# A change to a kernel

A Trainium2 kernel in Tile. Each change is traced through the code before it is run; then its result is given, and at the end why.

## The inputs

From the reference program:

~~~python
D_MODEL = 2048
BATCH = 1
SEQ = 256
DEPTH = 1
MEM_LEN = 256
CHUNK = 64
RET_HEADS = 4
RET_DK = 256
RET_DV = 256
GLA_HEADS = 4
GLA_DK = 128
GLA_DV = 256
GLA_LOWRANK = 16
GLA_TAU = 16.0
MIX_WIDTH = RET_HEADS * RET_DV + GLA_HEADS * GLA_DV
ROPE_BASE = 10000.0
MEM_HEADS = 4
MEM_HEAD_DIM = D_MODEL // MEM_HEADS
N_GROUPS = 4
EXPERTS_PER_GROUP = 8
N_EXPERTS = N_GROUPS * EXPERTS_PER_GROUP
EXPERT_FF = 512
FINE_TOP_K = 2
MOE_BLOCK = 128
LN_EPS = 1e-5
DEEPNORM_ALPHA = (2 * DEPTH) ** 0.25
DEEPNORM_BETA = (8 * DEPTH) ** -0.25
IN_SIZES = (RET_HEADS * RET_DK, RET_HEADS * RET_DK, RET_HEADS * RET_DV, RET_HEADS * RET_DV,
            GLA_HEADS * GLA_DK, GLA_HEADS * GLA_DK, GLA_HEADS * GLA_DV, GLA_HEADS * GLA_DV,
            GLA_LOWRANK)
IN_WIDTH = sum(IN_SIZES)
kernel_name = "hymba_retnet_gla_hmoe_deepnorm"
_drawn_inputs = setup_inputs
def setup_inputs(seed: int = 0) -> dict:
    key = jax.random.key(seed)
    ks = jax.random.split(key, 26)
    nrm = jax.random.normal
    L, D = DEPTH, D_MODEL
    offset = jax.random.randint(ks[2], (BATCH, 1), 0, 1024, dtype=jnp.int32)
    positions = offset + jnp.arange(SEQ, dtype=jnp.int32)[None, :]
    return {
        "x": nrm(ks[0], (BATCH, SEQ, D), jnp.float32),
        "mem": nrm(ks[1], (BATCH, MEM_LEN, D), jnp.float32),
        "positions": positions,
        "w_in": nrm(ks[3], (L, D, IN_WIDTH)) * D ** -0.5,
        "w_gla_a2": nrm(ks[4], (L, GLA_LOWRANK, GLA_HEADS * GLA_DK)) * GLA_LOWRANK ** -0.5,
        "b_gla_a": 0.1 * nrm(ks[5], (L, GLA_HEADS * GLA_DK)),
        "g_gla_norm": 1.0 + 0.02 * nrm(ks[6], (L, GLA_DV)),
        "w_mix_out": nrm(ks[7], (L, MIX_WIDTH, D)) * MIX_WIDTH ** -0.5 * DEEPNORM_BETA,
        "ln1_g": 1.0 + 0.02 * nrm(ks[8], (L, D)),
        "ln1_b": 0.02 * nrm(ks[9], (L, D)),
        "w_mq": nrm(ks[10], (L, D, D)) * D ** -0.5,
        "w_mk": nrm(ks[11], (L, D, D)) * D ** -0.5,
        "w_mv": nrm(ks[12], (L, D, D)) * D ** -0.5,
        "w_mo": nrm(ks[13], (L, D, D)) * D ** -0.5 * DEEPNORM_BETA,
        "ln2_g": 1.0 + 0.02 * nrm(ks[14], (L, D)),
        "ln2_b": 0.02 * nrm(ks[15], (L, D)),
        "w_route_group": nrm(ks[16], (L, D, N_GROUPS)) * D ** -0.5,
        "b_route_group": 0.01 * nrm(ks[17], (L, N_GROUPS)),
        "w_route_expert": nrm(ks[18], (L, D, N_EXPERTS)) * D ** -0.5,
        "b_route_expert": 0.01 * nrm(ks[19], (L, N_GROUPS, EXPERTS_PER_GROUP)),
        "w_exp_gate": nrm(ks[20], (L, N_EXPERTS, D, EXPERT_FF)) * D ** -0.5,
        "w_exp_up": nrm(ks[21], (L, N_EXPERTS, D, EXPERT_FF)) * D ** -0.5,
        "w_exp_down": nrm(ks[22], (L, N_EXPERTS, EXPERT_FF, D)) * EXPERT_FF ** -0.5 * DEEPNORM_BETA,
        "ln3_g": 1.0 + 0.02 * nrm(ks[23], (L, D)),
        "ln3_b": 0.02 * nrm(ks[24], (L, D)),
    }
def setup_inputs(seed=0):
    import zlib
    import numpy as np
    out = dict(_drawn_inputs(seed))
    spreads = {}
    factors = {'b_gla_a': 4.42,
     'g_gla_norm': 8.0,
     'b_route_group': 26.7,
     'b_route_expert': 13.577,
     'ln3_g': 8.314,
     'ln3_b': 8.186}
    for name, (base, spread) in spreads.items():
        noise = np.random.default_rng([zlib.crc32(name.encode()), seed]).standard_normal(out[name].shape)
        drawn = base * np.exp(spread * noise) if base else spread * noise
        out[name] = __import__('jax').numpy.asarray(drawn.astype(out[name].dtype))
    for name, factor in factors.items():
        out[name] = (out[name] * factor).astype(out[name].dtype)
    return out
~~~

## The kernel

This version passes the check below. Parts that the changes do not touch are left out, as marked.

~~~python
import math
from contextlib import ExitStack
import numpy as np
import concourse.bass as bass
import concourse.tile as tile
from concourse import mybir
from concourse.bass import ds
from concourse._compat import with_exitstack
F32 = mybir.dt.float32
F32R = mybir.dt.float32r
BF16 = mybir.dt.bfloat16
I32 = mybir.dt.int32
# ... lines 13 to 20 left out
NE = 32
FF = 512
CAP = 32
FIRST = 32
NU = 17
# ... lines 26 to 39 left out
def layer(ctx: ExitStack, tc: tile.TileContext, a, out):
    nc = tc.nc
    pe, act, dve, pool, sp = nc.tensor, nc.scalar, nc.vector, nc.gpsimd, nc.sync
    cp = ctx.enter_context(tc.tile_pool(name="cp", bufs=1))
    edge = ctx.enter_context(tc.tile_pool(name="edge", bufs=1, side="right"))
    edge.tile([128, 248], F32, name="edge")
    up = ctx.enter_context(tc.tile_pool(name="up", bufs=NU))
    hp_ = tc.alloc_tile_pool(name="hp", bufs=NH, side="right")
    sm = ctx.enter_context(tc.tile_pool(name="sm", bufs=2))
    ps = ctx.enter_context(tc.tile_pool(name="ps", bufs=4, space=PSUM))
    ctx.enter_context(tc.manual_schedule())
    def unit(shape, dt=F32, name="u"):
        return up.tile(shape, dt, name=name, tag="u")
    def half(shape, dt=F32, name="h"):
        return hp_.tile(shape, dt, name=name, tag="h")
    def s1(name, shape=(128, T), dt=F32):
        return sm.tile(list(shape), dt, name=name, tag="s1", bufs=6)
    def s2(name, shape=(128, 2, T), dt=F32):
        return sm.tile(list(shape), dt, name=name, tag="s2", bufs=9)
# ... lines 59 to 62 left out
    mm = pe.matmul
# ... lines 64 to 67 left out
    st_ = dict(loaded=0, split=0, ahead=1, raw=0)
    def dense_piece(w, c0, nk, ncol, k0):
        ap = a["w_dense"][len(pieces)].rearrange("p (k f) -> p k f", k=nk)
        specs.append((w, c0, nk, ncol, k0))
        def load():
            t = half([128, nk, ncol], name="wr")
            sp.dma_start(out=t, in_=ap)
            return t
        pieces.append((load, nk, ncol))
# ... lines 77 to 80 left out
    def pump():
        while st_["loaded"] < len(pieces) and st_["loaded"] - st_["split"] < st_["raw"]:
# ... lines 83 to 92 left out
    def xpump(n=1000):
        while n and xs["loaded"] < len(xpieces):
            _, kind, c = xpieces[xs["loaded"]]
            if xs[kind] + c > lim[kind]:
                break
# ... lines 98 to 107 left out
    def ensure_split(n):
        while st_["split"] < min(n, len(pieces)):
            i = st_["split"]
# ... lines 111 to 119 left out
            st_["split"] += 1
# ... lines 121 to 125 left out
    bgq = []
# ... lines 127 to 140 left out
    def step():
        a = step1(bgq)
        return step1(bgq2) or a
    def drain(gens=None):
        if gens is None:
            while bgq or bgq2:
                assert step(), "background stuck"
        else:
            for g in gens:
                for r in g:
                    assert r is not False
    def l1_block(ids, xT, evac, nbg=1):
        accs = [acc_ps() for _ in range(2)]
        for q, i in enumerate(ids):
            hi, lo = get_split(i)
            for kc in range(2):
                K = 2 * q + kc
                xt = xT[K // 4][:, K % 4]
                for t in range(2):
                    xh, xl = xt[:, 0, t * 128:(t + 1) * 128], xt[:, 1, t * 128:(t + 1) * 128]
                    mm(accs[t], xh, hi[:, kc], start=(K == 0), stop=False)
                    mm(accs[t], xh, lo[:, kc], start=False, stop=False)
                    mm(accs[t], xl, hi[:, kc], start=False, stop=(K == 15))
# ... lines 164 to 166 left out
    def l2_block(ids, xT, evac, nbg=1, pre=None):
        accs = [acc_ps() for _ in range(2)]
        for q, i in enumerate(ids):
# ... lines 170 to 172 left out
            for kc in range(4):
                K = q * 4 + kc
                xt = xT[K // 4][:, K % 4]
                for f in range(2):
                    wh, wl = hi[:, kc, f * 128:(f + 1) * 128], lo[:, kc, f * 128:(f + 1) * 128]
                    full = accs[f].rearrange("p (a b) -> p a b", a=2)
                    if K < 15:
                        mm(full, wh, xt, start=(K == 0), stop=False)
                        mm(accs[f][:, :T], wl, xt[:, 0], start=False, stop=False)
                    else:
                        mm(accs[f][:, :T], wl, xt[:, 0], start=False, stop=False)
                        mm(full, wh, xt, start=False, stop=True)
            for _ in range(nbg):
                step()
        evac(accs)
    def l2_sum(dst, acc, scale=None):
        t = s1("l2t")
        if scale is None:
            act.activation(t, acc[:, T:], AF.Copy)
            dve.tensor_tensor(dst, acc[:, :T], t, op=OP.add)
        else:
            act.activation(t, acc[:, T:], AF.Copy, scale=scale)
            dve.scalar_tensor_tensor(dst, acc[:, :T], scale, t, op0=OP.mult, op1=OP.add)
    def l1_ids(w, c0):
        return [dense_piece(w, c0, 2, 512, 2 * q) for q in range(8)]
# ... lines 198 to 204 stand in the diff
    ij = cB[:, 1536:1792]
    causal = cB[:, 1792:2048]
    ustr = cp.tile([128, 128], BF16, name="ustr")
    pool.iota(ij, pattern=[[1, T]], base=0, channel_multiplier=-1, allow_small_or_imprecise_dtypes=True)
    dve.tensor_scalar(ident, ij[:, :128], 0.0, None, op0=OP.is_equal)
    dve.tensor_scalar(ustr, ij[:, :128], 0.0, None, op0=OP.is_gt)
    warm = aux_ps([128, 128])
    for _ in range(6):
        mm(warm, ident, ident, start=True, stop=True)
    eps_t = cp.tile([128, 1], F32, name="eps_t")
    pool.memset(eps_t, EPS)
    ones = cp.tile([128, 128], F32, name="ones")
    pool.memset(ones, 1.0)
    pi = cp.tile([128, 2, 32], I32, name="pi")
    pool.iota(pi[:, 0], pattern=[[1, 32]], base=0, channel_multiplier=0)
    pool.iota(pi[:, 1], pattern=[[0, 32]], base=0, channel_multiplier=1)
    RQ, RK, RV, RG, GQ, GK, GV, GG = 0, 1024, 2048, 3072, 4096, 4608, 5120, 6144
    ids = {}
    for h in range(2):
        ids["gq", h] = l2_ids(w_in, GQ + 256 * h)
        ids["gk", h] = l2_ids(w_in, GK + 256 * h)
# ... lines 226 to 254 left out
    def make_T(src, dst, affine=None):
        for q in range(8):
            p = aux_ps([128, 2, T])
            for k in range(2):
                kc = 2 * q + k
                for t in range(2):
                    pe.transpose(p[:, k, t * 128:(t + 1) * 128], src(t, kc), ident)
# ... lines 262 to 265 left out
            else:
                g, b = affine
                f = s2("fT")
                for k in range(2):
                    kc = 2 * q + k
                    act.activation(f[:, k], p[:, k], AF.Identity, scale=g[:, kc:kc + 1], bias=b[:, kc:kc + 1])
# ... lines 272 to 274 left out
    def split_T(name):
        return [unit([128, 4, 2, T], F32R, name=f"{name}{i}") for i in range(4)]
    xT = split_T("xT")
    def split_x(dst, src):
        act.activation(dst[:, :, 0], src, AF.Copy)
        dve.tensor_tensor(dst[:, :, 1], src, dst[:, :, 0].bitcast(F32), op=OP.subtract)
    xraw = []
    def load_x(q):
        t = half([128, 4, T], name="xr4")
        sp.dma_start(out=t, in_=a["x_T"][:, 4 * q:4 * q + 4])
        xraw.append(t)
    def first(q):
        for k in ((0, 1) if q == 0 else (q + 1,)):
            if k < 4:
                load_x(k)
                load_one()
        for k in ((0, 1) if q == 0 else (q + 1,)):
            if k < 4:
                for c in (0, 2):
                    split_x(xT[k][:, c:c + 2], xraw[k][:, c:c + 2])
                ensure_split(k + 1)
        if q == 2:
            st_["raw"], st_["ahead"] = 2, 3
            pump()
    cA = unit([128, D], name="cA")
    pos_i = cA[:, 0:T].bitcast(I32)
    gnb = cA[:, T:2 * T]
    wgl = cA[:, 512:1024].rearrange("p (k f) -> p k f", k=16)
    wa2 = cA[:, 1024:1536]
# ... lines 304 to 311 stand in the diff
    pool.memset(wr, 0.0)
    pool.memset(br, -1e30)
    def bg_small():
        sp.dma_start(out=wgl[:, :, :16], in_=a["w_gl"])
        yield True
        for j in range(4):
            sp.dma_start(out=wa2[32 * j:32 * j + 16], in_=a["w_gla_a2"][0])
        sp.dma_start(out=bga, in_=bcast_rows(a["b_gla_a"][0], 512))
        yield True
        sp.dma_start(out=pos_i, in_=bcast_rows(a["positions"][0], T))
        sp.dma_start(out=invf, in_=a["inv_freq"])
# ... lines 323 to 331 stand in the diff
        sp.dma_start(out=br[:, 32:36], in_=bcast_rows(a["b_route_group"][0], 4))
# ... lines 333 to 338 stand in the diff
        xo = s1("xo", (128, 2, 32), I32)
        xf = s1("xf", (128, 3, 32))
        dve.tensor_scalar(xo[:, 0], pi[:, 1], 31, None, op0=OP.bitwise_and)
        dve.tensor_tensor(xo[:, 1], pi[:, 0], xo[:, 0], op=OP.bitwise_xor)
        dve.tensor_copy(xf[:, 0:2], xo)
        dve.tensor_copy(xf[:, 2], pi[:, 0])
        dve.tensor_tensor(xf[:, 2], xf[:, 2], xf[:, 0], op=OP.is_ge)
        dve.tensor_copy(ymask[:, 0], xf[:, 2])
        dve.tensor_tensor(xf[:, 1], xf[:, 1], xf[:, 2], op=OP.mult)
        for l in range(5):
            dve.tensor_scalar(ymask[:, 1 + l], xf[:, 1], float(2 ** l), None, op0=OP.is_ge)
        yield True
        yield from need("small")
        ang = s1("ang")
        nn = s1("nn")
        dve.tensor_copy(ang, pos_i)
        dve.tensor_scalar(ang, ang, invf, None, op0=OP.mult)
        MAGIC = 12582912.0
        dve.tensor_scalar(nn, ang, float(np.float32(1.0 / (2 * math.pi))), MAGIC, op0=OP.mult, op1=OP.add)
        dve.tensor_scalar(nn, nn, MAGIC, None, op0=OP.subtract)
        c1 = 6.28125
        r = 2 * math.pi - c1
        c2 = float(np.float32(math.floor(r * 2 ** 21) / 2 ** 21))
        c3 = float(np.float32(r - c2))
# ... lines 363 to 377 left out
        for h in range(4):
            lg = float(np.log1p(-np.exp2(np.float32(-5.0 - h))).astype(np.float32))
# ... lines 380 to 385 left out
    gqk = unit([128, 2, 4, T], name="gqk")
    vt, mixed = [], []
    rstat = cp.tile([128, 2, 4, 2], F32, name="rstat")
    gss = cp.tile([128, 2, 4], F32, name="gss")
    rrs = cp.tile([128, 2, 8], F32, name="rrs")
    def bg_gla():
        yield from need("consts")
        pg = aux_ps([128, 512])
        for k in range(4):
            for j in range(4):
                K = 4 * j + k
                mm(pg[32 * j:32 * j + 32].rearrange("p (a b) -> p a b", a=2), wgl[:, K],
                   xT[K // 4][:, K % 4].bitcast(F32), start=(k == 0), stop=(k == 3))
        glr = s1("glr")
        l2_sum(glr, pg)
        yield True
        yield True
        lx = unit([128, 2, 2, 512], name="lx")
# ... lines 404 to 417 left out
        gbE = unit([128, 2, 4, T], name="gbE")
# ... lines 419 to 429 left out
        Sa = unit([128, 3, 4, 128], name="Sa")
        S = [Sa[:, c] for c in range(3)]
        QK = [unit([128, 2, 4, T], name=f"QK{i}") for i in range(2)]
# ... lines 433 to 504 left out
        if not mixed:
            mixed.extend(unit([128, D], name=f"mixed{t}") for t in range(2))
# ... lines 507 to 524 left out
        g2 = sm.tile([128, 2, 4], F32, name="g2", bufs=1)
# ... lines 526 to 545 left out
    def bg_ret(h):
# ... lines 547 to 564 left out
        for t in range(2):
            st = sm.tile([128, 6], F32, name="st", bufs=2)
# ... lines 567 to 570 left out
        if h == 3:
            r2 = sm.tile([128, 2, 4], F32, name="r2", bufs=1)
# ... lines 573 to 608 left out
    bgq2.append(bg_small())
    bgq.append(bg_consts())
    bgq.append(bg_gla())
    for h in range(4):
        bgq.append(bg_ret(h))
# ... lines 614 to 617 left out
    vt.extend(unit([128, D], name=f"vt{t}") for t in range(2))
# ... lines 619 to 629 left out
    mtok = [unit([128, 8, T], name=f"mtok{t}") for t in range(2)]
    for t in range(2):
        sp.dma_start(out=mtok[t], in_=a["mem_T"][:, 8 * t:8 * t + 8])
# ... lines 633 to 639 left out
    bgq.append(bg_memT())
    for b in range(2):
        l1_block(ids["gg", b], xT, ev_gate(1024 + 512 * b, True))
    drain()
    kT = [unit([128, 8, T], name=f"kT{i}") for i in range(2)]
    mT = split_T("mT")
    def bg_mT():
        lnr = s1("lnr", (64, 128))
        for i, n in enumerate(("ln1_g", "ln1_b", "ln2_g", "ln2_b")):
            sp.dma_start(out=lnr[16 * i:16 * i + 16], in_=a[n].rearrange("l (k p) -> (l k) p", p=128))
# ... lines 650 to 653 left out
        act.activation(lnT, pl, AF.Copy)
        yield True
    bgq.append(bg_mT())
# ... lines 657 to 664 left out
    drain()
    vm = [unit([128, D], name=f"vm{t}") for t in range(2)]
# ... lines 667 to 673 left out
    h1 = [unit([128, D], name=f"h1_{t}") for t in range(2)]
    lnst = cp.tile([128, 2, 8, 6], F32, name="lnst")
    lnmv = cp.tile([128, 2, 2], F32, name="lnmv")
    lnrs = cp.tile([128, 2, 2], F32, name="lnrs")
    def load_res(b):
        xr = unit([128, 2, 1024], name="xr")
        sp.dma_start(out=xr, in_=x2.rearrange("(t p) d -> p t d", p=128)[:, :, 1024 * b:1024 * b + 1024])
# ... lines 681 to 694 left out
    nb1 = cp.tile([128, 2], F32, name="nb1")
# ... lines 696 to 706 left out
    def bg_h1T():
        yield True
        yield True
        yield from make_T(rows(h1), h1T, affine=(lnT[:, 0:16], lnT[:, 16:32]))
        flags.add("h1T")
    wrg = wr
    gsum = cp.tile([128, 2, NR], F32, name="gsum")
    def bg_router_consts():
        t = s1("wrs", (128, 3, NR))
        for i in range(2):
            w = s2("wrb", (128, 8, NR))
            dve.tensor_tensor(w, wr[:, 8 * i:8 * i + 8], lnT[:, 48 + 8 * i:56 + 8 * i, None].to_broadcast([128, 8, NR]),
                              op=OP.mult)
            dve.tensor_reduce(t[:, 1 + i], w.rearrange("p k f -> p f k"), axis=AX.X, op=OP.add)
        dve.tensor_tensor(t[:, 1], t[:, 1], t[:, 2], op=OP.add)
        yield True
        dve.tensor_tensor(wrg, wr, lnT[:, 32:48, None].to_broadcast([128, 16, NR]), op=OP.mult)
        dve.tensor_reduce(t[:, 0], wrg.rearrange("p k f -> p f k"), axis=AX.X, op=OP.add)
# ... lines 725 to 731 left out
    assert not bgq and not bgq2
    bgq.append(bg_h1T())
    bgq2.append(bg_router_consts())
    l1_block(ids["mv", 3], memT, ev_vm(3))
    def bg_affine(h, g1, b1):
        yield from need("h1T")
        for c in range(4):
            s = slice(c * 512, (c + 1) * 512)
            gt, bt = s2("lng", (128, 512)), s2("lnb", (128, 512))
            sp.dma_start(out=gt, in_=bcast_rows(g1, 512, c * 512))
            sp.dma_start(out=bt, in_=bcast_rows(b1, 512, c * 512))
# ... lines 743 to 766 left out
    def bg_att(h):
# ... lines 768 to 779 left out
        mx = sm.tile([128, 4, 2], F32, name="mx", bufs=2)
        dve.tensor_reduce(mx[:, 0], p, axis=AX.X, op=OP.max)
# ... lines 782 to 801 left out
        oT[h] = unit([128, 4, 2, T], F32R, name="oT")
# ... lines 803 to 816 left out
    def split_unit(src, his, los, shape, name):
        hi, lo = (unit(shape, F32R, name=name + x) for x in "HL")
        his.append(hi)
        los.append(lo)
        f = [x.rearrange("p a b -> p (a b)") if len(shape) == 3 else x for x in (src, hi, lo)]
# ... lines 822 to 837 left out
    bgq2.append(bg_kv())
    bgq2.append(bg_affine(h1, a["ln1_g"][0], a["ln1_b"][0]))
    st_["ahead"] = 2
    for b in range(8):
        l2_block(ids["mq", b], h1T, ev_q(b))
        if b % 2:
            bgq.append(bg_att(b // 2))
    att = list(bgq)
    rt = ctx.enter_context(tc.tile_pool(name="rt", bufs=1))
# ... lines 847 to 850 left out
    io4 = r([4, CAP], "io4")
    io1 = io4[:, 0]
    pool.iota(io4, pattern=[[0, 4], [1, CAP]], base=1, channel_multiplier=0, allow_small_or_imprecise_dtypes=True)
# ... lines 854 to 856 left out
    for i, n in enumerate(("ln2_g", "ln2_b", "ln3_g", "ln3_b")):
        sp.dma_start(out=lnrow[16 * i:16 * i + 16], in_=a[n].rearrange("l (k p) -> (l k) p", p=128))
    lga = cp.tile([128, 2, NR], F32, name="lga")
    pr_ = []
    def bg_router(c0, n):
        hts = []
        for q in range(0, n, 2):
# ... lines 864 to 873 left out
            hts.append(ht)
# ... lines 875 to 877 left out
            for k in range(n):
                mm(p[:, t], hts[k // 2][:, k % 2, t * 128:(t + 1) * 128], wrg[:, c0 + k],
                   start=(k == 0), stop=(k == n - 1))
        if c0:
            dve.tensor_tensor(lga, lga, p, op=OP.add)
        else:
            dve.tensor_copy(lga, p)
        yield True
    def mo_evac(t, c0, n, acc):
        d = h1[t][:, c0:c0 + n]
        dve.scalar_tensor_tensor(d, d, ALPHA, acc, op0=OP.mult, op1=OP.add)
    def mo_stats(t, c0, n):
        for c in range(c0, c0 + n, 256):
            dve.bn_stats(lnst[:, t, c // 256], h1[t][:, c:c + 256])
    par = []
    def bg_mo(c0, n, accs):
        for t in range(2):
            mo_evac(t, c0, n, accs[t])
            mo_stats(t, c0, n)
        yield True
# ... lines 898 to 915 stand in the diff
    def dn_rows(e):
        return wd[e].rearrange("(p k) f -> p k f", k=4)
    def dn_piece(e, k, c0, n, kind):
        def load():
            src = dn_rows(e)[:, k, c0:c0 + n]
            if kind == "s":
                ts = [s2("dn", (128, 512)) for _ in range(n // 512)]
                for i, t in enumerate(ts):
                    sp.dma_start(out=t, in_=src[:, 512 * i:512 * i + 512])
                return ts
            t = (unit if kind == "u" else half)([128, n], name="dn")
            sp.dma_start(out=t, in_=src)
            return [t[:, c:c + 512] for c in range(0, n, 512)]
        return xpiece(load, kind, n // 512 if kind == "s" else 1)
    def dn_pair(e, i):
        def load():
            t = pairs[0].tile([128, 2, D], F32, name="dp", tag="p")
            sp.dma_start(out=t, in_=dn_rows(e)[:, 2 * i:2 * i + 2])
            return [t[:, k, c:c + 512] for k in range(2) for c in range(0, D, 512)]
        return xpiece(load, "p", 1)
    def dn_cols(c0, n):
        def load():
            t = unit([128, 4, n], name="dn")
            sp.dma_start(out=t, in_=a["w_last"][:, 4 * c0:4 * c0 + 4 * n].rearrange("p (k f) -> p k f", k=4))
# ... lines 940 to 942 left out
    for e in range(NE):
        gu = [gu_piece(e, q, split=(e == 1 and q >= 8 - NSPLIT)) for q in range(len(early) if e == 1 else 0, 8)]
        if e == NE - 1:
# ... lines 946 to 952 left out
        else:
            dn = [dn_piece(e, 0, 0, D, "u")]
            for n, (k, c) in enumerate((k, c) for k in range(1, 4) for c in range(2)):
                if n == 5:
                    early = [gu_piece(1, q) for q in range(2)]
                dn.append(dn_piece(e, k, 1024 * c, 1024, "h" if n < 4 else "s"))
        eids[e] = gu, dn
    lim["u"] = NU - 10
    nstep = 0
    def mo_step():
# ... lines 963 to 968 left out
        if not bgq:
# ... lines 970 to 973 left out
    def mo_piece(i, b, h, kp):
        hi, lo = get_split(i)
        for kc in range(2):
            xt = oT[h][:, 2 * kp + kc]
            K = 4 * h + 2 * kp + kc
            for t in range(2):
                xh, xl = xt[:, 0, t * 128:(t + 1) * 128], xt[:, 1, t * 128:(t + 1) * 128]
                mm(accs[b][t], xh, hi[:, kc], start=(K == 0), stop=False)
                mm(accs[b][t], xh, lo[:, kc], start=False, stop=False)
                mm(accs[b][t], xl, hi[:, kc], start=False, stop=(K == 15))
# ... lines 984 to 988 left out
    drain(bgq)
    bgq.clear()
    lim.update(u=NU - 6, h=4, s=4)
    assert "affine" in flags
    for b in range(3):
# ... lines 994 to 996 left out
        par.append(bg_mo(512 * b, 512, accs[b]))
    pa = {b: [(aux_ps if b == 6 else acc_ps)([128, 256]) for _ in range(2)] for b in (6, 7)}
    for n, (b, q) in enumerate(MOQ):
        hi, lo = get_split(ids["mo", b][q])
        for kc in range(4):
            K = 4 * q + kc
            xt = oT[q][:, kc]
            for t in range(2):
                xh, xl = xt[:, 0, t * 128:(t + 1) * 128], xt[:, 1, t * 128:(t + 1) * 128]
                mm(pa[b][t], xh, hi[:, kc], start=(K == 0), stop=False)
                mm(pa[b][t], xh, lo[:, kc], start=False, stop=False)
                mm(pa[b][t], xl, hi[:, kc], start=False, stop=(K == 15))
# ... lines 1009 to 1014 left out
        if (b, q) == (6, 3):
            par.append(bg_mo(1536, 256, pa[6]))
# ... lines 1017 to 1021 left out
    drain()
    assert not any(next(g, False) for g in par)
    h2 = h1
# ... lines 1025 to 1027 left out
    for t in range(2):
        p = acc_ps([128, 2, 128])
        for k in range(2):
            pe.transpose(p[:, k], h2[t][:, (14 + k) * 128:(15 + k) * 128], ident)
        ht = s1("hTl", (128, 2, 128))
        act.activation(ht, p, AF.Copy)
        hts.append(ht)
# ... lines 1035 to 1053 left out
    pool.tensor_scalar(h2[1][:, 1280:], h2[1][:, 1280:], lnmv[:, 1, 0:1], lnrs[:, 1, 1:2],
                       op0=OP.subtract, op1=OP.mult)
    act.activation(h2[0], h2[0], AF.Identity, scale=lnrs[:, 0, 1:2], bias=nb[:, 0:1])
    act.activation(h2[1][:, :1280], h2[1][:, :1280], AF.Identity, scale=lnrs[:, 1, 1:2], bias=nb[:, 1:2])
# ... lines 1058 to 1064 left out
    def first_max(src, oh, nm):
        m, k = r([2, 5], nm + "m"), r([2, 5], nm + "k")
        dve.tensor_reduce(m, src, axis=AX.X, op=OP.max)
        dve.tensor_tensor(oh, src, bc(m[:, :, :, None], R5), op=OP.is_equal)
        dve.tensor_tensor(oh, oh, bc(desc[:, None, None, :], R5), op=OP.mult)
        dve.tensor_reduce(k, oh, axis=AX.X, op=OP.max)
        dve.tensor_tensor(oh, oh, bc(k[:, :, :, None], R5), op=OP.is_equal)
        return m
    o1, o2, rest = r(R5, "o1"), r(R5, "o2"), s1("rest", [128] + R5)
    m1 = first_max(lg, o1, "f1")
    dve.scalar_tensor_tensor(rest, o1, -3e38, lg, op0=OP.mult, op1=OP.add)
    m2 = first_max(rest, o2, "f2")
    a8 = r([2, 4, 8], "a8")
    dve.tensor_tensor(a8, o1[:, :, 0:4], o2[:, :, 0:4], op=OP.add)
    grp = bc(o1[:, :, 4, 0:4, None], [2, 4, 8])
    A = rt.tile([128, 2, NE], BF16, name="A")
    dve.tensor_tensor(A.rearrange("p t (g e) -> p t g e", g=4), a8, grp, op=OP.mult)
    prk = aux_ps([128, 2, NE])
    mm(prk[:, 0], ustr, A[:, 0], start=True, stop=True)
    mm(prk[:, 1], ones_b, A[:, 0], start=True, stop=False)
    mm(prk[:, 1], ustr, A[:, 1], start=False, stop=True)
    for _ in range(4):
        mm(warm[:, :128], ident, ident, start=True, stop=True)
    rk1 = r([2, NE], "rk1")
    dve.scalar_tensor_tensor(rk1, prk, 1.0, A, op0=OP.add, op1=OP.mult)
    def onehot(dst, e0, n):
        dve.tensor_tensor(dst, bc(io1[:, None, None, :], [2, n, CAP]),
# ... lines 1092 to 1103 stand in the diff
        m = 4 if e0 else 2
        for q in range(16 // m):
# ... lines 1106 to 1112 stand in the diff
                    act.activation(t_[:, kc], p[:, k], AF.Identity, scale=ln2g[:, kc:kc + 1], bias=ln2b[:, kc:kc + 1])
                else:
                    dve.tensor_scalar(t_[:, kc], p[:, k], ln2g[:, kc:kc + 1], ln2b[:, kc:kc + 1],
                                      op0=OP.mult, op1=OP.add)
            yield True
    first = gather(*batches[0])
    for _ in range(3):
        next(first)
    W = r([2, NE], "W")
    cmx, thr, nov = r([1], "cmx"), r([8], "thr"), r([1], "nov")
    nit = rt.tile([128, 1], I32, name="nit")
    cur = r([2], "cur")
    ioe = r([NE], "ioe")
    pool.iota(thr, pattern=[[CAP, 8]], base=FIRST, channel_multiplier=0, allow_small_or_imprecise_dtypes=True)
    pool.memset(cur[:, 0:1], 0.0)
    pool.memset(cur[:, 1:2], float(FIRST))
    pool.iota(ioe, pattern=[[1, NE]], base=0, channel_multiplier=0, allow_small_or_imprecise_dtypes=True)
    def bg_gates():
        ex = s1("ex", (128, 2, 5, 9))
        dve.tensor_tensor(ex[:, :, :, 0:8], lg, bc(m1[:, :, :, None], R5), op=OP.subtract)
        dve.tensor_tensor(ex[:, :, :, 8], m2, m1, op=OP.subtract)
        act.activation(ex, ex, AF.Exp)
        act.activation(nb, nb, AF.Silu)
        p1, p2, den = r([2, 5], "p1"), r([2, 5], "p2"), r([2, 5], "den")
        dve.tensor_reduce(p1, ex[:, :, :, 0:8], axis=AX.X, op=OP.add)
        dve.reciprocal(p1, p1)
        dve.tensor_tensor(p2, ex[:, :, :, 8], p1, op=OP.mult)
        dve.tensor_tensor(den, p1, p2, op=OP.add)
        dve.reciprocal(den, den)
        dve.tensor_tensor(den, den, bc(p1[:, :, 4:5], [2, 5]), op=OP.mult)
        dve.tensor_tensor(p1, p1, den, op=OP.mult)
        dve.tensor_tensor(p2, p2, den, op=OP.mult)
        dve.tensor_tensor(o1[:, :, 0:4], o1[:, :, 0:4], bc(p1[:, :, 0:4, None], [2, 4, 8]), op=OP.mult)
        dve.tensor_tensor(o2[:, :, 0:4], o2[:, :, 0:4], bc(p2[:, :, 0:4, None], [2, 4, 8]), op=OP.mult)
        dve.tensor_tensor(a8, o1[:, :, 0:4], o2[:, :, 0:4], op=OP.add)
        dve.tensor_tensor(W.rearrange("p t (g e) -> p t g e", g=4), a8, grp, op=OP.mult)
        pct = aux_ps([128, NE])
        mm(pct, ones_b, A[:, 0], start=True, stop=False)
        mm(pct, ones_b, A[:, 1], start=False, stop=True)
        dve.tensor_reduce(cmx, pct, axis=AX.X, op=OP.max)
        dve.tensor_scalar(thr, thr, cmx, None, op0=OP.is_lt)
        dve.tensor_reduce(nov, thr, axis=AX.X, op=OP.add)
        dve.tensor_scalar(nit, nov, float(NE), None, op0=OP.mult)
        yield True
    def overflow():
        n = nc.values_load(nit[0:1, 0:1], min_val=0, max_val=8 * NE,
                           skip_runtime_bounds_check_because="a sum of eight comparisons times NE")
        with tc.If(n > 0):
            with tc.For_i(0, n, 1) as i:
                e = i % NE
                ot = s1("ot")
                sel, rs, ws, ge = (ot[:, 0:32], ot[:, 32:34].rearrange("p (a b) -> p a b", b=1),
                                   ot[:, 34:36].rearrange("p (a b) -> p a b", b=1), ot[:, 36:37])
                jk, oP, oG = (ot[:, 64 * i:64 * i + 64].rearrange("p (a b) -> p a b", a=2) for i in (1, 2, 3))
                dve.tensor_scalar(sel, ioe, cur[:, 0:1], None, op0=OP.is_equal)
                for dst, src in ((rs, rk1), (ws, W)):
                    dve.tensor_tensor(jk, src, bc(sel[:, None, :], [2, NE]), op=OP.mult)
                    dve.tensor_reduce(dst, jk, axis=AX.X, op=OP.add)
                dve.tensor_scalar(rs, rs, cur[:, 1:2], None, op0=OP.subtract)
                for t in range(2):
                    dve.tensor_scalar(oP[:, t], ov1, rs[:, t], None, op0=OP.is_equal)
                    dve.tensor_scalar(oG[:, t], oP[:, t], ws[:, t], None, op0=OP.mult)
                dve.tensor_scalar(cur[:, 0:1], cur[:, 0:1], 1.0, None, op0=OP.add)
                dve.tensor_scalar(ge, cur[:, 0:1], float(NE), None, op0=OP.is_ge)
                for k, v in ((0, -float(NE)), (1, float(CAP))):
                    dve.scalar_tensor_tensor(cur[:, k:k + 1], ge, v, cur[:, k:k + 1], op0=OP.mult, op1=OP.add)
# ... lines 1179 to 1185 stand in the diff
                                      op0=OP.mult, op1=OP.add)
                pt = aux_ps([CAP, T])
                for t in range(2):
                    pe.transpose(pt[:, t * 128:(t + 1) * 128], oG[:, t], ident)
                oGT = s1("oGT", (CAP, T))
# ... lines 1191 to 1199 stand in the diff
                hh = sm.tile([128, 128], F32, name="ehh", tag="e", bufs=1)
                act.activation(hh, pgu[0], AF.Silu)
# ... lines 1202 to 1208 stand in the diff
                    for j in range(4):
                        w = s2("ow", (128, 512))
                        pool.dma_start(out=w, in_=wd[ds(e, 1)].rearrange("o (k p) f -> p (o k) f", p=128)[:, k, 512 * j:512 * j + 512])
                        mm(py[32 * j:32 * j + 32], hht[:, 32 * k:32 * k + 32], w, start=(k == 0), stop=(k == 3))
                oys = [s2("oy", (CAP, 512)) for _ in range(4)]
                for j in range(4):
                    act.activation(oys[j], py[32 * j:32 * j + 32], AF.Copy)
                for t in range(2):
                    for c in range(4):
                        p = aux_ps([128, 512])
                        mm(p, oGT[:, t * 128:(t + 1) * 128], oys[c], start=True, stop=True)
                        d = fo[t][:, c * 512:(c + 1) * 512]
                        dve.tensor_tensor(d, d, p, op=OP.add)
    ov1 = r([CAP], "ov1")
    pool.iota(ov1, pattern=[[1, CAP]], base=1, channel_multiplier=0, allow_small_or_imprecise_dtypes=True)
    fo = []
    def row_bcast(i, c):
        p = aux_ps([128, 512])
        for k in range(4):
            r0 = 16 * i + 4 * c + k
            mm(p[:, k * 128:(k + 1) * 128], ident[:64, r0:r0 + 1].to_broadcast([64, 128]), lnrow, start=True, stop=True)
        return p
    def bg_resid():
        fo.extend(unit([128, D], name=f"fo{t}") for t in range(2))
        for c in range(4):
            sl = slice(c * 512, c * 512 + 512)
            g, b = row_bcast(0, c), row_bcast(1, c)
            for t in range(2):
                dve.scalar_tensor_tensor(fo[t][:, sl], h2[t][:, sl], ALPHA, g, op0=OP.mult, op1=OP.mult)
# ... lines 1238 to 1240 left out
    def bg_gb3():
        gb3.extend(unit([128, D], name=n) for n in ("g3", "b3"))
        raw, r3 = unit([6, D], name="raw3"), unit([6, D], F32R, name="row3")
        gb3.append(r3)
        for i, k, n in ((0, 4, "ln3_g"), (4, 2, "ln3_b")):
            sp.dma_start(out=raw[i:i + k], in_=bcast_rows(a[n][0], D, parts=k))
# ... lines 1247 to 1252 left out
        hi = unit([6, D], F32R, name="hi3")
# ... lines 1254 to 1262 left out
    def slots(es):
        n = len(es)
        P = s1("Pg", (128, 2, 4, CAP))
        for t in range(2):
            for i in range(n):
                dst, io = (P[:, t], io4) if n == 1 else (P[:, t, i], io1)
                dve.tensor_scalar(dst, io, rk1[:, t, es[i]:es[i] + 1], W[:, t, es[i]:es[i] + 1],
                                  op0=OP.is_equal, op1=OP.mult)
        yield True
        m = 128 if n == 1 else 32 * n
        p = aux_ps([128, T])
        for t in range(2):
            pe.transpose(p[:m, t * 128:(t + 1) * 128], P[:, t].rearrange("p a b -> p (a b)")[:, :m], ident)
        g = GT[es] = s1("GT")
        act.activation(g[:m], p[:m], AF.Copy)
        yield True
    def combine(es):
        yield from slots(es)
        m = 32 * len(es)
        y = ys.pop(es[0] // GB)
        for t in range(2):
            for c in range(4):
                p = aux_ps([128, 512])
                mm(p, GT[es][:m, t * 128:(t + 1) * 128], y[:m, c * 512:(c + 1) * 512], start=True, stop=True)
                d = fo[t][:, c * 512:(c + 1) * 512]
                dve.tensor_tensor(d, d, p, op=OP.add)
# ... lines 1289 to 1296 stand in the diff
            step()
        if e == LAST:
            bgq.append(slots((LAST,)))
        if e == 2:
            lim["u"] = U1
        if e == LAST - 4:
            lim["u"] = U2
        if e == 3:
            bgq.append(bg_resid())
        if e == 5 and OVERFLOW:
# ... lines 1307 to 1316 stand in the diff
            if q % 2 == 0:
                wup, wgate = xtake(gu_ids[q]), xtake(gu_ids[q + 1])
            for k in range(2 * (q % 2), 2 * (q % 2) + 2):
                kc = 4 * (q // 2) + k
                for j in range(4):
                    w = (wup if j < 2 else wgate)[k].rearrange("p (f c) -> p f c", c=4)
                    mm(pg[32 * j:32 * j + 32].rearrange("p (f c) -> p f c", c=2), xe[e][:, kc],
                       w[:, :, 2 * (j % 2):2 * (j % 2) + 2],
                       start=(kc == 0), stop=(kc == 15))
            if e or q > 3:
                step()
            if e == LAST and q < 4:
                step()
        if e == 0:
            lim["u"] = NU - 5
        if e == 1:
            hp_.release()
# ... lines 1334 to 1339 stand in the diff
        step()
# ... lines 1341 to 1354 stand in the diff
                n += 1
        if e % GB == 0:
            ys[e // GB] = unit([128, D], name="ys")
        for j in range(4):
            act.activation(ys[e // GB][32 * (e % GB):32 * (e % GB) + 32, 512 * j:512 * j + 512],
                           py[32 * j:32 * j + 32], AF.Copy)
        if e % GB == GB - 1:
# ... lines 1362 to 1367 stand in the diff
    nbr = s1("nbr", (128, 2, 6))
    pool.memset(nbr, 1.0)
    def down(i):
        c0, n = LASTC[i]
        py = acc_ps([128, n])
        k = 0
        for w in xtake(dn_ids[i]):
            mm(py[32 * k:32 * k + 32], hht[:, 32 * k:32 * k + 32], w, start=True, stop=True)
            k += 1
        yq[i] = s2("ys", (128, n))
        act.activation(yq[i], py, AF.Copy)
    def finish(i):
        c0, n = LASTC[i]
        sl = slice(c0, c0 + n)
        for t in range(2):
            p = aux_ps([128, n])
            mm(p, GT[(LAST,)][:, t * 128:(t + 1) * 128], yq[i], start=True, stop=True)
            dve.tensor_tensor(fo[t][:, sl], fo[t][:, sl], p, op=OP.add)
        for t in range(2):
            for c in range(c0, c0 + n, 256):
# ... lines 1388 to 1407 left out
        pe.transpose(pn[:, t * 128:(t + 1) * 128], nbr[:, t], ident)
    act.activation(nbT, pn, AF.Copy)
    def store(t, sl):
        sp.dma_start(out=out[0, t * 128:(t + 1) * 128, sl], in_=fo[t][:, sl])
    sl = slice(1536, D)
    d = fo[1][:, sl]
    act.activation(d, d, AF.Identity, scale=lnrs[:, 1, 1:2], bias=nb[:, 1:2])
    pool.tensor_tensor(d, d, g3[:, sl], op=OP.mult)
    pool.tensor_tensor(d, d, b3[:, sl], op=OP.add)
    d = fo[0][:, sl]
    dve.scalar_tensor_tensor(d, d, lnmv[:, 0, 0:1], g3[:, sl], op0=OP.subtract, op1=OP.mult)
    dve.scalar_tensor_tensor(d, d, lnrs[:, 0, 1:2], b3[:, sl], op0=OP.mult, op1=OP.add)
    store(0, sl)
    for i, (t, c) in enumerate((t, c) for t in range(2) for c in range(3)):
        sl = slice(c * 512, (c + 1) * 512)
        p = acc_ps()
        mm(p, nbT[:, t * 128:(t + 1) * 128], row3[:, sl], start=True, stop=True)
        dve.scalar_tensor_tensor(fo[t][:, sl], fo[t][:, sl], lnrs[:, t, 1:2], p, op0=OP.mult, op1=OP.add)
        store(t, sl)
        if i == 1:
# ... lines 1428 to 1434 stand in the diff
    f = np.float32(10000.0) ** (-np.arange(half, dtype=np.float32) / np.float32(half))
    return {"inv_freq": f.astype(np.float32).reshape(128, 1)}
# ... lines 1437 to 1448 stand in the diff
    import concourse.bacc as bacc
    from concourse.bass_utils import run_bass_kernel_spmd
    nc = bacc.Bacc("TRN2", target_bir_lowering=False, num_devices=1, dynamic_dma_scratch_size=2048)
    arrays, aps = {}, {}
    inputs = {n: np.asarray(v) for n, v in inputs.items()}
    feed = {n: np.ascontiguousarray(inputs[n]) for n in _INS}
    feed.update(_consts())
    feed.update({n: np.ascontiguousarray(v) for n, v in _layout(inputs).items()})
    for n, v in feed.items():
        arrays[f"in_{n}"] = v
        aps[n] = nc.dram_tensor(f"in_{n}", v.shape, mybir.dt.from_np(v.dtype), kind="ExternalInput").ap()
    out = nc.dram_tensor("out_0", (1, T, D), F32, kind="ExternalOutput").ap()
    with tile.TileContext(nc) as tc:
        specs = layer(tc, aps, out)
    assert len(specs) == ND
    for i, (w, c0, nk, n, k0) in enumerate(specs):
        feed["w_dense"][i] = _rows(inputs[w][0], c0, n, k0, nk)
    r = run_bass_kernel_spmd(nc, [arrays], core_ids=[0])
    return r.results[0]["out_0"]
~~~

## The check

Each version is built for the chip and then run in the instruction-level simulator with its race detector on. The run must end, and the outputs must be finite and agree with the reference within bounds. A version can fail by a data race, a semaphore race, a deadlock, NaN or inf, wrong values, a read of memory that it has not written, or a refusal by the build. The simulator fills memory that was never written with NaN and refuses most reads of bytes that still belong to an earlier tile. Tile gives a tile its slot at its first write; tiles of one tag take their slots in the order in which the code first writes them, while other ready work may be reordered; a deadlock over slots is found when the kernel is built.

## Change 1, to the kernel above

~~~diff
--- before.py
+++ after.py
@@ -198,7 +198,7 @@
     def l2_ids(w, c0):
         return [dense_piece(w, c0, 4, 256, 4 * q) for q in range(4)]
     ident = cp.tile([128, 128], F32, name="ident")
-    cp.tile([128, 216], F32, name="fill")
+    cp.tile([128, 248], F32, name="fill")
     cB = unit([128, D], name="cB")
     sincos = cB[:, 0:512].rearrange("p (a b) -> p a b", a=2)
     Dm = cB[:, 512:1536].rearrange("p (h n) -> p h n", h=4)
@@ -304,8 +304,6 @@
     bga = cA[:, 1536:2048]
     pool.memset(cA[:, 512:1536], 0.0)
     invf = cp.tile([128, 1], F32, name="invf")
-    ln2g = cp.tile([128, 16], F32, name="ln2g")
-    ln2b = cp.tile([128, 16], F32, name="ln2b")
     NR = 40
     wr = cp.tile([128, 16, NR], F32, name="wr")
     br = cp.tile([128, NR], F32, name="br")
@@ -323,9 +321,6 @@
         sp.dma_start(out=gnb, in_=bcast_rows(a["g_gla_norm"][0], 256))
         flags.add("small")
         yield True
-        sp.dma_start(out=ln2g, in_=a["ln2_g"].rearrange("l (p k) -> (l p) k", k=16))
-        sp.dma_start(out=ln2b, in_=a["ln2_b"].rearrange("l (p k) -> (l p) k", k=16))
-        yield True
         sp.dma_start(out=wr[:, :, 32:36], in_=a["w_route_group"][0].rearrange("(k p) f -> p k f", p=128))
         sp.dma_start(out=wr[:, :, 0:32], in_=a["w_route_expert"][0].rearrange("(k p) f -> p k f", p=128))
         yield True
@@ -333,6 +328,7 @@
         sp.dma_start(out=br[:, 0:32], in_=bcast_rows(a["b_route_expert"][0].rearrange("g e -> (g e)"), 32))
         yield True
     lnT = cp.tile([128, 64], F32, name="lnT")
+    ln2g, ln2b = lnT[:, 32:48], lnT[:, 48:64]
     ymask = cp.tile([128, 6, 32], mybir.dt.uint8, name="ymask")
     def bg_consts():
         dve.tensor_scalar(causal, ij, 0.0, None, op0=OP.is_ge)
@@ -898,18 +894,17 @@
         if n == 512:
             yield True
         yield from bg_router(c0 // 128, n // 128)
-    wg, wu, wd = a["w_exp_gate"][0], a["w_exp_up"][0], a["w_exp_down"][0]
+    wgu, wd = a["w_gu"], a["w_exp_down"][0]
     eids = {}
     def xpiece(load, kind, n):
         xpieces.append((load, kind, n))
         return len(xpieces) - 1
     def gu_piece(e, q, split=False):
         def load():
-            src = (wg if q % 2 else wu)[e].rearrange("(p k) f -> p k f", k=16)
-            k0, n = 4 * (q // 2), 2 if split else 4
+            n = 2 if split else 4
             ts = [(half if split else unit)([128, n, FF], name="gu") for _ in range(4 // n)]
             for i, t in enumerate(ts):
-                sp.dma_start(out=t, in_=src[:, k0 + n * i:k0 + n * i + n])
+                sp.dma_start(out=t, in_=wgu[e, q].rearrange("p (k f) -> p k f", k=4)[:, n * i:n * i + n])
             return [t[:, k] for t in ts for k in range(n)]
         return xpiece(load, *(("h", 2) if split else ("u", 1)))
     pairs = []
@@ -1092,12 +1087,17 @@
                           bc(rk1[:, :, e0:e0 + n, None], [2, n, CAP]), op=OP.is_equal)
     GB = 4
     NB = NE // GB
-    batches = [(4 * b, 4) for b in range(NB)]
+    batches = [(0, 2), (2, 2)] + [(4 * b, 4) for b in range(1, NB)]
+    xe0 = []
     xe = {}
     def gather(e0, n):
         P = s1("P", (128, 2, n, CAP))
         onehot(P, e0, n)
-        t_ = unit([128, 16, n * CAP], name="xe")
+        if e0 == 2:
+            t_ = xe0[0][:, :, 2 * CAP:]
+        else:
+            xe0.append(unit([128, 16, 4 * CAP], name="xe"))
+            t_ = xe0[-1][:, :, :n * CAP]
         for i in range(n):
             xe[e0 + i] = t_[:, :, i * CAP:(i + 1) * CAP]
         yield True
@@ -1106,7 +1106,7 @@
             p = aux_ps([128, m, n * CAP])
             for k in range(m):
                 for t in range(2):
-                    mm(p[:, k], h2[t][:, m * q + k::16], P[:, t], start=(t == 0), stop=(t == 1))
+                    mm(p[:, k], h2[t][:, (m * q + k) * 128:(m * q + k + 1) * 128], P[:, t], start=(t == 0), stop=(t == 1))
             for k in range(m):
                 kc = m * q + k
                 if q % 2:
@@ -1179,7 +1179,7 @@
                 px = aux_ps([128, 16, CAP])
                 for kc in range(16):
                     for t in range(2):
-                        mm(px[:, kc], h2[t][:, kc::16], oP[:, t], start=(t == 0), stop=(t == 1))
+                        mm(px[:, kc], h2[t][:, kc * 128:(kc + 1) * 128], oP[:, t], start=(t == 0), stop=(t == 1))
                 ox = s2("ox", (128, 16, CAP))
                 for kc in range(16):
                     dve.tensor_scalar(ox[:, kc], px[:, kc], ln2g[:, kc:kc + 1], ln2b[:, kc:kc + 1],
@@ -1191,9 +1191,10 @@
                 act.activation(oGT, pt, AF.Copy)
                 pgu = [acc_ps([128, 128]) for _ in range(2)]
                 for kc in range(16):
-                    for pg, ww in zip(pgu, (wg, wu)):
+                    for pg, g in zip(pgu, (1, 0)):
                         w = s2("ow", (128, 512))
-                        pool.dma_start(out=w, in_=ww[ds(e, 1)].rearrange("o (p k) f -> p (o k) f", k=16)[:, kc])
+                        c = 512 * (kc % 4)
+                        pool.dma_start(out=w, in_=wgu[ds(e, 1)].rearrange("o q p f -> p (o q) f")[:, 2 * (kc // 4) + g, c:c + 512])
                         for j in range(4):
                             mm(pg[32 * j:32 * j + 32], ox[:, kc], w[:, 128 * j:128 * j + 128],
                                start=(kc == 0), stop=(kc == 15))
@@ -1202,7 +1203,7 @@
                 dve.tensor_tensor(hh, pgu[1], hh, op=OP.mult)
                 ph = aux_ps([128, 128])
                 pe.transpose(ph, hh, ident)
-                hht = sm.tile([128, 128], F32, name="eht", tag="et", bufs=1)
+                hht = sm.tile([128, 128], F32, name="eht", tag="et", bufs=2)
                 act.activation(hht, ph, AF.Copy)
                 py = acc_ps()
                 for k in range(4):
@@ -1289,8 +1290,11 @@
                 if c % 2:
                     yield True
     LAST = NE - 1
-    for e in range(NE):
-        for x in batches[1:]:
+    def gate_up(e):
+        if e == 2:
+            drain(bgq)
+            bgq.clear()
+        for x in batches[2:]:
             if x[0] == e + 2:
                 bgq.append(gather(*x))
         while e not in xe:
@@ -1307,10 +1311,8 @@
             overflow()
         if e == LAST - 2:
             bgq.append(bg_gb3())
-        gu_ids, dn_ids = eids[e]
+        gu_ids = eids[e][0]
         pg = acc_ps([128, 256])
-        if e == 1:
-            bgq.append(bg_gates())
         for q in range(8):
             if e == 0 and 0 < q < 7:
                 next(first)
@@ -1334,6 +1336,7 @@
             pairs.append(ctx.enter_context(tc.tile_pool(name="pp", bufs=NP, side="right", reuse_waits="tile")))
             lim["p"] = NP
             xpump()
+            bgq.extend((bg_gates(), gather(*batches[1])))
         hh = sm.tile([64, 256], F32, name="ehh", tag="e", bufs=1)
         act.activation(hh, pg[64:], AF.Silu)
         dve.tensor_tensor(hh, pg[:64], hh, op=OP.mult)
@@ -1341,14 +1344,13 @@
         pt = acc_ps([128, 2, 64])
         for b in range(2):
             pe.transpose(pt[:, b], hh[:, b::2], ident[:64, :64])
-        hht = sm.tile([128, 4, 32], F32, name="eht", tag="et", bufs=1)
+        hht = sm.tile([128, 4, 32], F32, name="eht", tag="et", bufs=2)
         act.activation(hht.rearrange("p (a b) t -> p b a t", a=2), pt.rearrange("p b (a t) -> p b a t", a=2), AF.Copy)
-        hht = hht.rearrange("p k t -> p (k t)")
-        if e == LAST:
-            break
+        return hht.rearrange("p k t -> p (k t)")
+    def down_all(e, hht):
         py = acc_ps()
         n = 0
-        for i in dn_ids:
+        for i in eids[e][1]:
             for w in xtake(i):
                 k, j = divmod(n, 4)
                 mm(py[32 * j:32 * j + 32], hht[:, 32 * k:32 * k + 32], w, start=(k == 0), stop=(k == 3))
@@ -1362,6 +1364,14 @@
             bgq.append(combine(tuple(range(e - GB + 1, e + 1))))
         if e == LAST - 1:
             bgq.append(combine(tuple(range(LAST - LAST % GB, LAST))))
+    first_h = gate_up(0)
+    for e in range(1, LAST):
+        h = gate_up(e)
+        if e == 1:
+            down_all(0, first_h)
+        down_all(e, h)
+    hht = gate_up(LAST)
+    dn_ids = eids[LAST][1]
     drain()
     g3, b3, row3 = gb3
     yq = {}
@@ -1428,7 +1438,7 @@
             store(1, slice(1536, D))
     return specs
 _INS = ["x", "positions", "w_gla_a2", "b_gla_a", "g_gla_norm", "ln1_g", "ln1_b", "ln2_g", "ln2_b",
-        "w_route_group", "b_route_group", "w_route_expert", "b_route_expert", "w_exp_gate", "w_exp_up", "w_exp_down",
+        "w_route_group", "b_route_group", "w_route_expert", "b_route_expert", "w_exp_down",
         "ln3_g", "ln3_b"]
 def _consts():
     half = 128
@@ -1437,12 +1447,14 @@
 def _rows(m, c0, n, k0, nk):
     return m[128 * k0:128 * (k0 + nk), c0:c0 + n].reshape(nk, 128, n).transpose(1, 0, 2).reshape(128, nk * n)
 def _layout(inputs):
+    gate, up = (inputs[n][0].reshape(NE, 4, 4, 128, 512) for n in ("w_exp_gate", "w_exp_up"))
     last = inputs["w_exp_down"][0][NE - 1].reshape(128, 4, D)
     return {
         "x_T": _rows(inputs["x"][0].T, 0, T, 0, 16).reshape(128, 16, T),
         "mem_T": _rows(inputs["mem"][0].T, 0, T, 0, 16).reshape(128, 16, T),
         "w_gl": _rows(inputs["w_in"][0], 7168, 16, 0, 16).reshape(128, 16, 16),
         "w_last": np.concatenate([last[:, :, c:c + n].reshape(128, 4 * n) for c, n in LASTC], axis=1),
+        "w_gu": np.stack([up, gate], axis=2).transpose(0, 1, 2, 4, 3, 5).reshape(NE, 8, 128, 2048),
         "w_dense": np.empty((ND, 128, 1024), np.float32),
     }
 def kernel(**inputs):
~~~

### Trace

**Step 1. The hunks, in order.**
- `fill` goes from 216 to 248 floats in `cp`.
- `ln2g` and `ln2b` stop being `cp` tiles and lose their DMAs. They become views `lnT[:, 32:48]` and `lnT[:, 48:64]`.
- `gu_piece` reads the new DRAM array `w_gu`.
- `batches` starts with (0,2),(2,2). Both write one `xe` unit through `xe0`.
- Both gathers read `h2` in contiguous 128-column blocks instead of stride 16.
- The overflow gather and its weight DMAs follow the same layout.
- Tag `et` gets 2 slots.
- The expert loop is split into `gate_up` and `down_all`, with order gate 0, gate 1, down 0, down 1, gate 2, and so on.
- `bg_gates` and the (2,2) gather are queued after the `pp` pool opens. A drain is added at e == 2.
- `_INS` and `_layout` change on the host.

**Step 2. Space.** `cp` gains 32 floats, 128 B per partition, and loses two 16-float tiles, 128 B. The net is zero. `et` has a largest tile of 128 floats, so one more slot is 512 B. The whole SBUF total cannot be formed from the printed lines (`NH`, `NP` and `rt` are partly hidden). Growth is small.

**Step 3. Who writes `ln2g` now?** `bg_mT` loads four vectors as `rearrange("l (k p) -> (l k) p", p=128)` into rows 16*i, and ends with `act.activation(lnT, pl, AF.Copy)`. So `lnT[p, 32+k]` should be ln2_g[128k+p]. The transpose lines are hidden, but `bg_router_consts` already reads columns 32 to 47 as the scale and 48 to 63 as the shift. The drain following `bg_mT` comes long before `gather`. `lnrow` is loaded separately and does not touch `lnT`. The write precedes the first read.

**Step 4. Does the contraction index agree?** For chunk kc, lane p, the old meaning was feature 16p+kc and the new one is 128kc+p.
- `h2[t][:, (m*q+k)*128 : ...]` gives output partition p = feature 128kc+p. For (0,2), m=2 and q runs 0..7, so kc is 0..15. For (2,2), m=4 and q runs 0..3, so kc is again 0..15.
- In `_layout`, `reshape(NE,4,4,128,512)` gives row 512a+128b+p. Stacking `[up, gate]` at axis 2 and transposing gives (NE,4,2,128,4,512), reshaped to (NE,8,128,2048). Index q = 2a+g, with g=0 for up, and columns are b*512+f.
- `wgu[e, q]` viewed `p (k f)` with k=4 gives kc = 4*(q//2)+k, which matches `kc = 4 * (q // 2) + k`. Even q is up, as `wup` expects.
- Split pieces take k 0..1, then 2..3.

All three agree, and the scale columns of step 3 use the same index.

**Step 5. Overflow.** `zip(pgu, (1, 0))` puts gate in `pgu[0]`, which goes to Silu. Row `2*(kc//4)+g`: kc=0 gives 1 and 0; kc=7 gives 3 and 2 with c=1536; kc=15 gives 7 and 6 with c=1536. The last slice ends at 2048, in bounds. The DMA destination is [128,512], as is the source. The tag of `eht` has two slots. Closed.

**Step 6. The shared `xe` unit.** `gather(0,2)` appends a [128,16,128] tile, 8 KiB, the same as [128,D], and takes columns 0..63. It starts through `first` before any other gather, so `xe0[0]` exists when (2,2) runs. Can `first` fall short? It yields once after the one-hot and eight times in the q loop, 9 in all. Three calls precede the loop, and `0 < q < 7` makes six. At q=0, kc 0,1 are needed and kc 0..3 are written. At q=6, kc 12,13 are needed and 0..15 are written. At q=7 all are written. Expert 1 reads columns 32..63, written by the same generator.

(2,2) writes columns 64..127, `xe[2]` being columns 64..95. Could expert 2 read an unfinished half? `xe` is filled in at the generator's first yield, so `while e not in xe` would not protect it. The new `if e == 2: drain(bgq)` runs the generator to its end first. PSUM for (2,2) is 4*64 floats, 1 KiB, inside one bank.

**Step 7. Later gathers and gates.** `batches[2:]` begins at (4,4), queued at e=2 as before. `W` is written by `bg_gates`, drained at e=2. Its readers are `slots`, through `combine` after e=3 and directly at e == LAST, and `overflow` at e == 5. `rk1` is ready before either gather. Nothing reads `W` too soon.

**Step 8. `hht` over two experts.** `hht(0)` is written in `gate_up(0)` and read in `down_all(0)`, after `hht(1)` is written. Two slots hold both. `hht(2)` needs slot 0, whose last read is in `down_all(0)`, earlier on the tensor queue. With one slot this would deadlock, at a guess; with two it does not. For the last expert, `hht` and `dn_ids` are bound before `down` is called.

**Step 9. Expert 0's down pieces.** They are one unit, four halves and four `s2` tiles. They now stay held through `gate_up(1)`. Unit count: 1 plus up to 8 gate/up pieces is 9, below `NU - 5` = 12. `s2` needs 4 of 9. If `NSPLIT` is positive, expert 1's split pieces also ask for `h`, while `lim` was last seen at `h=4`. `NSPLIT`, `xtake` and any later raise of `lim["h"]` are left out, so this is not decided.

**Step 10. `hp_.release()` before `down_all(0)`.** At e == 1 the pool is released, `pp` opens on the same side, and `xpump()` may issue a pair load. Only then does `down_all(0)` read the four halves. Does the load overwrite them? Tile's release of a tile depends on all its accessors, and `pp` has `reuse_waits="tile"`. On that rule a pair load landing on such a half waits for the matmuls of `down_all(0)`, though they are written later.

Is that a cycle? Those matmuls need `hht(0)`, made in `gate_up(0)`, and expert 0's down loads, which stand before expert 1's remaining gate pieces in `xpieces` and so are already issued on the sync queue. The gates and the (2,2) gather issue no sync DMA. Nothing that `down_all(0)` needs stands behind the pair load, so the wait ends. Whether the builder refuses an access after a pool release is not printed, and the Trainium skill does not say.

**Step 11. PSUM order.** `py` of expert 0 is allocated after `pt` of expert 1 has been evacuated. Each accumulator keeps its own tile, and the start flags per 32-row strip are unchanged.

**Step 12. Weighing.** The layout change is consistent on host and chip, the shared `xe` half is closed by the drain, and `hht` has its second slot. The riskiest access is `down_all(0)` reading halves after `hp_.release()`. What closes it is that Tile's releases follow every accessor. The forecast is a pass, with the half quota and the released pool as the remaining doubts.

Verdict before the run: it passes the check (chance of passing: 60 in 100).

### Result

The version passed the check.

## Why change 1 passed

A near version read memory that it had not written, or went out of bounds:

~~~text
RuntimeError: Attempt to read data for sbuf tensor xe_7409 (id: 1144) accessed memory that's potentially conflicting with
  - oT_6568 (line 52, id: 1021)
~~~

From that version to this one:

~~~diff
--- before.py
+++ after.py
@@ -1292,4 +1292,7 @@
     LAST = NE - 1
     def gate_up(e):
+        if e == 2:
+            drain(bgq)
+            bgq.clear()
         for x in batches[2:]:
             if x[0] == e + 2:
~~~

Experts 0 to 3 share one `unit([128, 16, 4 * CAP], name="xe")`. The first gather writes columns 0 to 63. `gather(2, 2)`, queued only at e == 1, writes columns 64 to 127 through `xe0[0][:, :, 2 * CAP:]`. Its entries `xe[e0 + i]` are set before its first `yield True`, so `while e not in xe:` is satisfied before any of those columns is written.

What keeps this right is `if e == 2:` with `drain(bgq)`. It runs the queued gates and gather to their end before expert 2's matmuls are written into the program.

The near version differs only in lacking those lines. Its message says a read of `xe_7409` met bytes of `oT_6568`, an earlier tile of the same tag `u`. The tile had its slot from the first half's write, but the bytes read still belonged to `oT`. The message names no instruction. The likely reader is expert 2's gate/up matmul, reaching columns 64 to 95 for a `kc` that the gather had not yet written.

The rule comes from the message and the stated check: most reads of bytes that still belong to an earlier tile are refused.

On a chip. No chip run of this version is shown, and a pass in the simulator leaves that open.

The trace in hindsight. The forecast was right. Step 6 decided it: it saw that `while e not in xe` "would not protect it" and named the drain, exactly the near version's missing lines. Its counts hold: nine yields, three calls before the loop and six inside.

Step 8's "With one slot this would deadlock" is a wrong guess: the matmuls of `down_all(0)` need nothing from `hht(1)`, so there is no cycle, only a wait; that variant was not run. Step 9 left the half quota open on hidden lines. Step 10 rested on a reading of `reuse_waits="tile"`. The pass settles both doubts in the simulator: the build accepts reads after `hp_.release()`, and the quota suffices.

Step 12 called the released halves the riskiest access; the run that failed points to the shared `xe` half instead.

To carry over. When two background generators fill halves of one tile, check that the second has run to its end before its first reader is written; a name entered in a dictionary before the writes is no proof that the bytes are there.
